# A change to a kernel

A Trainium2 kernel in Tile. Each change is traced through the code before it is run; then its result is given, and at the end why.

## The reference

~~~python
import jax, jax.numpy as jnp
from jax import lax
import numpy as np
D_MODEL = 1024
BATCH = 1
SEQ = 512
DEPTH = 1
CHUNK = 64
HEAD_DIM = 64
N_HEADS_A = 8
N_HEADS_B = 8
WIDTH_A = N_HEADS_A * HEAD_DIM
WIDTH_B = N_HEADS_B * HEAD_DIM
LEFT_CHUNKS = 8
BAND = (LEFT_CHUNKS + 1) * CHUNK
MAX_REL = 128
N_REL = 2 * MAX_REL + 1
SB_BLOCK = 128
N_EXPERTS = 16
N_GROUPS = 4
EXPERTS_PER_GROUP = N_EXPERTS // N_GROUPS
TOP_K = 2
D_EXPERT = 512
ALPHA = (2 * DEPTH) ** 0.25
BETA_INIT = (8 * DEPTH) ** -0.25
LN_EPS = 1e-5
SPLIT_A = 3 * WIDTH_A
SPLIT_B = SPLIT_A + 3 * WIDTH_B
PROJ_COLS = SPLIT_B + 2 * D_MODEL
kernel_name = "hybrid_chunked_relpos_stickbreaking_grouped_moe_deepnorm"
def layer_norm(x, g, b):
    xf = x.astype(jnp.float32)
    mu = jnp.mean(xf, axis=-1, keepdims=True)
    var = jnp.mean(jnp.square(xf - mu), axis=-1, keepdims=True)
    return ((xf - mu) * lax.rsqrt(var + LN_EPS)).astype(x.dtype) * g + b
def chunked_relpos_attention(q, k, v, rel_bias):
    b, h, s, dh = q.shape
    n_chunks = s // CHUNK
    pad = LEFT_CHUNKS * CHUNK
    k_pad = jnp.pad(k, ((0, 0), (0, 0), (pad, 0), (0, 0)))
    v_pad = jnp.pad(v, ((0, 0), (0, 0), (pad, 0), (0, 0)))
    q_chunks = q.reshape(b, h, n_chunks, CHUNK, dh).transpose(2, 0, 1, 3, 4)
    qi = jnp.arange(CHUNK)[:, None]
    kj = jnp.arange(BAND)[None, :]
    dist = pad + qi - kj
    rel_idx = jnp.clip(dist, -MAX_REL, MAX_REL) + MAX_REL
    bias = rel_bias[:, rel_idx].astype(jnp.float32)
    scale = dh ** -0.5
    def one_chunk(args):
        c, qc = args
        start = c * CHUNK
        kb = lax.dynamic_slice_in_dim(k_pad, start, BAND, axis=2)
        vb = lax.dynamic_slice_in_dim(v_pad, start, BAND, axis=2)
        scores = jnp.einsum('bhqd,bhkd->bhqk', qc, kb).astype(jnp.float32) * scale + bias
        valid = (kj + start - pad) >= 0
        scores = jnp.where(valid[None, None], scores, -jnp.inf)
        p = jax.nn.softmax(scores, axis=-1).astype(v.dtype)
        return jnp.einsum('bhqk,bhkd->bhqd', p, vb)
    out = lax.map(one_chunk, (jnp.arange(n_chunks), q_chunks))
    return out.transpose(1, 2, 0, 3, 4).reshape(b, h, s, dh)
def stick_breaking_attention(q, k, v):
    b, h, s, dh = q.shape
    n_blocks = s // SB_BLOCK
    scale = dh ** -0.5
    q_blocks = q.reshape(b, h, n_blocks, SB_BLOCK, dh).transpose(2, 0, 1, 3, 4)
    key_pos = jnp.arange(s)
    def one_block(args):
        blk, qb = args
        q_pos = blk * SB_BLOCK + jnp.arange(SB_BLOCK)
        z = jnp.einsum('bhqd,bhkd->bhqk', qb, k).astype(jnp.float32) * scale
        before = (key_pos[None, :] < q_pos[:, None])[None, None]
        log_beta = jax.nn.log_sigmoid(z)
        log_keep = jnp.where(before, jax.nn.log_sigmoid(-z), 0.0)
        suffix = lax.cumsum(log_keep, axis=3, reverse=True) - log_keep
        a = jnp.where(before, jnp.exp(log_beta + suffix), 0.0).astype(v.dtype)
        return jnp.einsum('bhqk,bhkd->bhqd', a, v)
    out = lax.map(one_block, (jnp.arange(n_blocks), q_blocks))
    return out.transpose(1, 2, 0, 3, 4).reshape(b, h, s, dh)
def hybrid_mixer(x, w_in, rel_bias, w_up_a, w_up_b, w_out):
    b, s, _ = x.shape
    proj = x @ w_in
    qkv_a, qkv_b, gate_logits = jnp.split(proj, [SPLIT_A, SPLIT_B], axis=-1)
    def to_heads(t, n):
        return t.reshape(b, s, 3, n, HEAD_DIM).transpose(2, 0, 3, 1, 4)
    qa, ka, va = to_heads(qkv_a, N_HEADS_A)
    qb, kb, vb = to_heads(qkv_b, N_HEADS_B)
    ya = chunked_relpos_attention(qa, ka, va, rel_bias)
    yb = stick_breaking_attention(qb, kb, vb)
    ya = ya.transpose(0, 2, 1, 3).reshape(b, s, WIDTH_A) @ w_up_a
    yb = yb.transpose(0, 2, 1, 3).reshape(b, s, WIDTH_B) @ w_up_b
    gate_a, gate_b = jnp.split(jax.nn.sigmoid(gate_logits), 2, axis=-1)
    return (gate_a * ya + gate_b * yb) @ w_out
def grouped_top2_moe(x, w_router, b_router, w_gate, w_up, w_down):
    b, s, d = x.shape
    x2d = x.reshape(b * s, d)
    logits = x2d.astype(jnp.float32) @ w_router.astype(jnp.float32) + b_router.astype(jnp.float32)
    probs = jax.nn.softmax(logits, axis=-1)
    grouped = probs.reshape(-1, N_GROUPS, EXPERTS_PER_GROUP)
    group_idx = jnp.argmax(jnp.max(grouped, axis=-1), axis=-1)
    in_group = jnp.take_along_axis(grouped, group_idx[:, None, None], axis=1)[:, 0]
    top_w, top_i = lax.top_k(in_group, TOP_K)
    top_w = top_w / jnp.sum(top_w, axis=-1, keepdims=True)
    expert_id = group_idx[:, None] * EXPERTS_PER_GROUP + top_i
    combine = jnp.sum(jax.nn.one_hot(expert_id, N_EXPERTS, dtype=jnp.float32) * top_w[..., None], axis=1)
    combine = combine.astype(x.dtype)
    out = jnp.zeros_like(x2d)
    for e in range(N_EXPERTS):
        hdn = jax.nn.silu(x2d @ w_gate[e]) * (x2d @ w_up[e])
        out = out + combine[:, e:e + 1] * (hdn @ w_down[e])
    return out.reshape(b, s, d)
def setup_inputs(seed: int = 0) -> dict:
    key = jax.random.key(seed)
    ks = jax.random.split(key, 16)
    f32 = jnp.float32
    col_scale = np.ones((PROJ_COLS,), np.float32)
    col_scale[2 * WIDTH_A:3 * WIDTH_A] = BETA_INIT
    col_scale[SPLIT_A + 2 * WIDTH_B:SPLIT_B] = BETA_INIT
    x = jax.random.normal(ks[0], (BATCH, SEQ, D_MODEL), f32)
    w_in = jax.random.normal(ks[1], (DEPTH, D_MODEL, PROJ_COLS), f32) * D_MODEL ** -0.5 * jnp.asarray(col_scale)
    rel_bias = jax.random.normal(ks[2], (DEPTH, N_HEADS_A, N_REL), f32) * 0.1
    w_up_a = jax.random.normal(ks[3], (DEPTH, WIDTH_A, D_MODEL), f32) * WIDTH_A ** -0.5 * BETA_INIT
    w_up_b = jax.random.normal(ks[4], (DEPTH, WIDTH_B, D_MODEL), f32) * WIDTH_B ** -0.5 * BETA_INIT
    w_out = jax.random.normal(ks[5], (DEPTH, D_MODEL, D_MODEL), f32) * D_MODEL ** -0.5 * BETA_INIT
    ln1_g = 1.0 + 0.02 * jax.random.normal(ks[6], (DEPTH, D_MODEL), f32)
    ln1_b = 0.02 * jax.random.normal(ks[7], (DEPTH, D_MODEL), f32)
    w_router = jax.random.normal(ks[8], (D_MODEL, N_EXPERTS), f32) * D_MODEL ** -0.5
    b_router = 0.01 * jax.random.normal(ks[9], (N_EXPERTS,), f32)
    w_gate = jax.random.normal(ks[10], (DEPTH, N_EXPERTS, D_MODEL, D_EXPERT), f32) * D_MODEL ** -0.5 * BETA_INIT
    w_up = jax.random.normal(ks[11], (DEPTH, N_EXPERTS, D_MODEL, D_EXPERT), f32) * D_MODEL ** -0.5 * BETA_INIT
    w_down = jax.random.normal(ks[12], (DEPTH, N_EXPERTS, D_EXPERT, D_MODEL), f32) * D_EXPERT ** -0.5 * BETA_INIT
    ln2_g = 1.0 + 0.02 * jax.random.normal(ks[13], (DEPTH, D_MODEL), f32)
    ln2_b = 0.02 * jax.random.normal(ks[14], (DEPTH, D_MODEL), f32)
    return {"x": x, "w_in": w_in, "rel_bias": rel_bias, "w_up_a": w_up_a, "w_up_b": w_up_b,
            "w_out": w_out, "ln1_g": ln1_g, "ln1_b": ln1_b, "w_router": w_router,
            "b_router": b_router, "w_gate": w_gate, "w_up": w_up, "w_down": w_down,
            "ln2_g": ln2_g, "ln2_b": ln2_b}
def reference(x, w_in, rel_bias, w_up_a, w_up_b, w_out, ln1_g, ln1_b, w_router,
              b_router, w_gate, w_up, w_down, ln2_g, ln2_b):
    for l in range(DEPTH):
        mixed = hybrid_mixer(x, w_in[l], rel_bias[l], w_up_a[l], w_up_b[l], w_out[l])
        x = layer_norm(ALPHA * x + mixed, ln1_g[l], ln1_b[l])
        ffn = grouped_top2_moe(x, w_router, b_router, w_gate[l], w_up[l], w_down[l])
        x = layer_norm(ALPHA * x + ffn, ln2_g[l], ln2_b[l])
    return x
_drawn_inputs = setup_inputs
def setup_inputs(seed=0):
    import zlib
    import numpy as np
    out = dict(_drawn_inputs(seed))
    spreads = {}
    factors = {'rel_bias': 8.0, 'w_up_a': 4.006, 'b_router': 16.346, 'ln2_g': 7.529, 'ln2_b': 7.885}
    for name, (base, spread) in spreads.items():
        noise = np.random.default_rng([zlib.crc32(name.encode()), seed]).standard_normal(out[name].shape)
        drawn = base * np.exp(spread * noise) if base else spread * noise
        out[name] = __import__('jax').numpy.asarray(drawn.astype(out[name].dtype))
    for name, factor in factors.items():
        out[name] = (out[name] * factor).astype(out[name].dtype)
    return out
~~~

## The kernel

This version passes the check below. Parts that the changes do not touch are left out, as marked.

~~~python
from contextlib import ExitStack
import concourse.bass as bass
import concourse.tile as tile
from concourse import mybir
from concourse._compat import with_exitstack
F32 = mybir.dt.float32
F32R = mybir.dt.float32r
BF = mybir.dt.bfloat16
I32 = mybir.dt.int32
AF = mybir.ActivationFunctionType
OP = mybir.AluOpType
AX = mybir.AxisListType
P = 128
S = 512
D = 1024
KT = D // P
NT = S // P
HD = 64
NE = 16
DE = 512
CAP = 128
ALPHA = 2.0 ** 0.25
EPS = 1e-5
SCALE = HD ** -0.5
NEG = -1.0e30
BIG = 16384
HUGE = 2.0 ** 100
NG = 8
NRAW = 22
NRAW3 = 11
AHEAD = 4
RAW1 = 2
EARLY = 2
RING = 4
NXG = 2
LASTP = 180
WARM = 8
NWO1 = 2
@with_exitstack
def kernel_body(ctx: ExitStack, tc: tile.TileContext, xT, x, wq, wv, relr, wupa, wupb, wout,
                      ln1g, ln1b, wrt, brt, gbc, wg, wu, wd, ln2g, ln2b, out):
    nc = tc.nc
    PSUM = bass.MemoryType.PSUM
    def sb(name, bufs=1, side="left"):
        return tc.tile_pool(name=name, bufs=bufs, side=side, reuse_waits="tile")
    def ps(name):
        return tc.tile_pool(name=name, bufs=1, space=PSUM, reuse_waits="tile")
    const = ctx.enter_context(sb("const"))
    ring = ctx.enter_context(sb("ring"))
    dram = ctx.enter_context(tc.tile_pool(name="dram", bufs=1, space=bass.MemoryType.DRAM))
    ctx.enter_context(nc.allow_non_contiguous_dma(reason="row layouts"))
    x1d = dram.tile([S, D], F32, name="x1d")
    accd = dram.tile([S, D], F32, name="accd")
    jp = const.tile([P, P], I32, name="jp")
    nc.gpsimd.iota(jp, pattern=[[1, P]], base=0, channel_multiplier=-1)
    ident = const.tile([P, P], F32, name="ident")
    nc.vector.tensor_scalar(ident, jp, 0.0, None, op0=OP.is_equal)
    identb = const.tile([P, P], BF, name="identb")
    nc.vector.tensor_scalar(identb, jp, 0.0, None, op0=OP.is_equal)
    sbmask = const.tile([P, P], BF, name="sbmask")
    nc.vector.tensor_scalar(sbmask, jp, 0.0, NEG, op0=OP.is_ge, op1=OP.mult)
    tri = const.tile([P, P], BF, name="tri")
    nc.vector.tensor_scalar(tri, jp, 0.0, None, op0=OP.is_gt)
    half = const.tile([P, 1], F32, name="half")
    nc.gpsimd.memset(half, 0.5)
    mhalf = const.tile([P, 1], F32, name="mhalf")
    nc.gpsimd.memset(mhalf, -0.5)
    ones = const.tile([P, P], BF, name="ones")
    nc.gpsimd.memset(ones, 1.0)
    onesf = const.tile([P, P], F32, name="onesf")
    nc.gpsimd.memset(onesf, 1.0)
    slots = const.tile([P, P], F32, name="slots")
    nc.gpsimd.iota(slots, pattern=[[1, P]], base=1, channel_multiplier=0,
                   allow_small_or_imprecise_dtypes=True)
    off4 = const.tile([P, NT], F32, name="off4")
    nc.gpsimd.iota(off4, pattern=[[-P, NT]], base=1, channel_multiplier=0,
                   allow_small_or_imprecise_dtypes=True)
    c16 = const.tile([P, NE], F32, name="c16")
    nc.gpsimd.iota(c16, pattern=[[-1, NE]], base=NE, channel_multiplier=0, allow_small_or_imprecise_dtypes=True)
    tokf = const.tile([P, NT, NE], F32, name="tokf")
    nc.gpsimd.iota(tokf, pattern=[[P, NT], [0, NE]], base=BIG, channel_multiplier=1,
                   allow_small_or_imprecise_dtypes=True)
    part = const.tile([P, 1], BF, name="part")
    nc.gpsimd.iota(part, pattern=[[0, 1]], base=0, channel_multiplier=1, allow_small_or_imprecise_dtypes=True)
    aux = const.tile([P, NT], BF, name="aux")
    nc.gpsimd.iota(aux, pattern=[[P, NT]], base=-BIG, channel_multiplier=0,
                   allow_small_or_imprecise_dtypes=True)
    wide = const.tile([P, 512], BF, name="wide")
    nc.vector.memset(wide, 1.0)
    ordered, pe_order = [False], [False]
    def ko(ins):
        pe = pe_order[0] and ins.ins.engine == mybir.EngineType.PE
        return tc.keep_in_program_order(ins) if ordered[0] or pe else ins
    def split_hi(raw, eng="a"):
        hi = ring.tile([P, 1024], F32R, name="whi", bufs=RING)
        lo = ring.tile([P, 1024], F32R, name="wlo", bufs=RING)
        if eng == "a":
            ko(nc.scalar.activation(hi, raw, AF.Copy))
        else:
            ko(nc.vector.tensor_copy(hi, raw))
        return raw, hi, lo
    def split_lo(raw, hi, lo, eng="v"):
        e = nc.vector if eng == "v" else nc.gpsimd
        ko(e.tensor_tensor(lo, raw, hi.bitcast(F32), op=OP.subtract))
        return hi, lo
    def split(raw, eng="a", leng="v"):
        return split_lo(*split_hi(raw, eng), leng)
    def split_w(src):
        raw = raw1.tile([P, 1024], F32, name="raw", bufs=RAW1)
        nc.sync.dma_start(raw, src)
        return split(raw)
    def busy(o, n):
        for _ in range(n):
            ko(nc.tensor.matmul(o, wide[:, :P], wide, start=True, stop=True))
    def mm3(o, ahi, alo, bhi, blo, start, stop):
        ko(nc.tensor.matmul(o, ahi, bhi, start=start, stop=False))
        ko(nc.tensor.matmul(o, ahi, blo, start=False, stop=False))
        ko(nc.tensor.matmul(o, alo, bhi, start=False, stop=stop))
# ... lines 119 to 127 left out
    at = e_at.enter_context(sb("at", side="right"))
    aps = e_at.enter_context(ps("aps"))
    xhi = xpool.tile([P, KT, S], F32R, name="xhi")
    xlo = xpool.tile([P, KT, S], F32R, name="xlo")
    VT = []
    OH = [opool.tile([P, 4, S], F32R, name=f"ohi{b}") for b in range(2)]
    OL = [opool.tile([P, 4, S], F32R, name=f"olo{b}") for b in range(2)]
    def load_x(c, first):
        raw = at.tile([P, 1024], F32, name="xr", bufs=2)
        if c == 0:
            w = raw1.tile([P, 1024], F32, name="raw", bufs=RAW1)
            hi = ring.tile([P, 1024], F32R, name="whi", bufs=RING)
            lo = ring.tile([P, 1024], F32R, name="wlo", bufs=RING)
# ... lines 141 to 143 left out
        for k, cs in enumerate(parts):
            n = 2 // len(parts)
            nc.sync.dma_start(raw[:, cs].rearrange("p (k t) -> p k t", k=n),
                              xT[(2 * c + k) * P:(2 * c + k + n) * P].rearrange("(k p) t -> p k t", p=P))
            if c == 0:
                nc.scalar.dma_start(w[:, cs], first[:, cs])
        for k in range(2):
            cs = slice(k * 512, (k + 1) * 512)
            nc.scalar.activation(xhi[:, 2 * c + k], raw[:, cs], AF.Copy)
            nc.vector.tensor_tensor(xlo[:, 2 * c + k], raw[:, cs], xhi[:, 2 * c + k].bitcast(F32), op=OP.subtract)
            if c == 0:
                nc.scalar.activation(hi[:, cs], w[:, cs], AF.Copy)
                nc.vector.tensor_tensor(lo[:, cs], w[:, cs], hi[:, cs].bitcast(F32), op=OP.subtract)
        return (hi, lo) if c == 0 else None
    def values(b):
        VT.append(at.tile([P, NT, 512], F32, name=f"v{b}"))
        acc = [aps.tile([P, 512], F32, name="s" if i < 2 else "tp", bufs=2) for i in range(NT)]
        for c in range(4):
            w = load_x(c, wv[b, c]) if b == 0 else None
            hi, lo = w or split_w(wv[b, c])
            for k in range(2):
                for i in range(NT):
                    kt = 2 * c + k
                    ts = slice(i * P, (i + 1) * P)
                    mm3(acc[i], xhi[:, kt, ts], xlo[:, kt, ts], hi[:, k * 512:(k + 1) * 512],
                        lo[:, k * 512:(k + 1) * 512], kt == 0, kt == KT - 1)
        for i in range(NT):
            nc.scalar.activation(VT[b][:, i], acc[i], AF.Copy)
    def project(col, done, psum=None):
        st = {}
        def step(kt):
            if kt == 0:
                st["w"] = split_w(wq[col])
                st["o"] = psum() if psum else aps.tile([P, S], F32, name="pj", bufs=3)
            hi, lo = st["w"]
            cs = slice(kt * P, (kt + 1) * P)
            mm3(st["o"], hi[:, cs], lo[:, cs], xhi[:, kt], xlo[:, kt], kt == 0, kt == KT - 1)
            if kt == KT - 1:
                done(st["o"])
        return [lambda kt=kt: step(kt) for kt in range(KT)]
    def qk_proj(b, pr):
        heads = [[], []]
        sgn = -SCALE if b == 0 else SCALE
        def q_done(pq):
            for h in range(2):
                hs = slice(h * HD, (h + 1) * HD)
                q = at.tile([P, S], F32R, name="q", bufs=4)
                nc.scalar.activation(q[0:HD], pq[hs], AF.Copy, scale=sgn)
                nc.vector.scalar_tensor_tensor(q[HD:P], pq[hs], sgn, q[0:HD].bitcast(F32),
                                               op0=OP.mult, op1=OP.subtract)
                heads[h].append(q)
        def k_done(pk):
            for h in range(2):
                hs = slice(h * HD, (h + 1) * HD)
                k1 = at.tile([P, S], F32R, name="k1", bufs=4)
                k2 = at.tile([P, S], F32R, name="k2", bufs=4)
                for z in range(2):
                    nc.scalar.activation(k1[z * HD:(z + 1) * HD], pk[hs], AF.Copy)
                for z in range(2):
                    nc.vector.tensor_tensor(k2[z * HD:(z + 1) * HD], pk[hs], k1[0:HD].bitcast(F32),
                                            op=OP.subtract)
                heads[h] += [k1, k2]
        return project(12 * b + pr, q_done), project(12 * b + 4 + pr, k_done), heads
    def scores(hd, i, mask):
        q, k1, k2 = hd
        n = (i + 1) * P
        nn = max(n, 256)
        s = aps.tile([P, S], F32, name="s", bufs=2)
        qs = q[:, i * P:(i + 1) * P]
        ko(nc.tensor.matmul(s[:, :nn], qs, k1[:, :nn], start=True, stop=False))
        ko(nc.tensor.matmul(s[:, :nn], qs, k2[:, :nn], start=False, stop=not mask))
        if mask:
            ko(nc.tensor.matmul(s[:, n - P:n], identb, sbmask, start=False, stop=True))
        return s
    class Head:
        def __init__(self, b, pr, h, hd):
            self.b, self.h, self.head, self.hd = b, h, 2 * pr + h, hd
            self.p, self.off = [], 0
        def S(self, i):
            (self.softmax if self.b == 0 else self.sticks)(i)
        def softmax(self, i):
            if i == 0:
                self.tb = at.tile([P, S], F32, name="bt", bufs=2)
# ... lines 227 to 229 left out
                self.st = at.tile([P, 3, NT], F32, name="st", bufs=2)
# ... lines 231 to 233 left out
            l = at.tile([P, S], F32, name="l", bufs=2)
            nc.vector.tensor_tensor_reduce(l[:, :n], s[:, :n], self.tb[:, S - n:], scale=1.0, scalar=-NEG,
                                           op0=OP.add, op1=OP.min, accum_out=st[:, 0, i:i + 1])
            p = at.tile([P, S], F32, name="p", bufs=6)
# ... lines 238 to 242 left out
        def sticks(self, i):
            n = (i + 1) * P
            s = scores(self.hd, i, True)
            kp = at.tile([P, S], F32, name="l", bufs=2)
            nc.scalar.activation(kp[:, :n], s[:, :n], AF.Sigmoid, scale=-1.0)
            bt = at.tile([P, S], F32, name="bt", bufs=2)
            nc.scalar.activation(bt[:, :n], s[:, :n], AF.Sigmoid)
            g = at.tile([P, S], F32, name="g", bufs=2)
            nc.vector.tensor_tensor_scan(g[:, :n][:, ::-1], kp[:, :n][:, ::-1], kp[:, :n][:, ::-1],
                                         1.0, op0=OP.mult, op1=OP.bypass)
            p = at.tile([P, S], F32, name="p", bufs=6)
# ... lines 254 to 256 left out
        def T(self, u):
            if u == 0:
                self.pT = at.tile([P, 1280], F32, name="pT", bufs=2)
            tp = aps.tile([P, S], F32, name="tp", bufs=2)
# ... lines 261 to 270 left out
        def V(self, pv):
            hs = slice(self.h * HD, (self.h + 1) * HD)
            cs = slice(self.head * HD, (self.head + 1) * HD)
            off = 0
            for j in range(NT):
                n = S - j * P
                ko(nc.tensor.matmul(pv[hs, j * P:], VT[self.b][:, j, cs], self.pT[:, off:off + n],
                                    start=j == 0, stop=j == NT - 1))
                off += n
    logits = []
    def gate(c, b, g, psum=None):
        def done(pg):
            if phase[0]:
                nc.scalar.activation(g, pg, AF.Sigmoid)
            else:
                nc.scalar.activation(g, pg, AF.Copy)
                logits.append(g)
        return project(24 + 8 * b + c, done, psum)
    early, queue, phase = {}, [], [0]
    for n in range(NG):
        c, b = divmod(n, 2)
        early[c, b] = gpool.tile([P, S], F32, name=f"ge{n}")
        queue += gate(c, b, early[c, b])
    def run(steps, n=KT):
        for f in steps[:n]:
            f()
        del steps[:n]
    pe_order[0] = True
    pairs = [(b, pr) for b in range(2) for pr in range(4)]
    busy(aps.tile([P, S], F32, name="pv", bufs=1), WARM)
# ... lines 301 to 306 left out
    def products(k):
        b, pr = pairs[k // 2]
        if k % 2 == 0:
            pvs.append(aps.tile([P, S], F32, name="pv", bufs=1))
        heads_[k].V(pvs[-1])
        if k % 2:
            nc.scalar.activation(OH[b][:, pr], pvs[-1], AF.Copy)
            nc.vector.tensor_tensor(OL[b][:, pr], pvs[-1], OH[b][:, pr].bitcast(F32), op=OP.subtract)
    pvs = []
    for k in range(2 * len(pairs)):
# ... lines 317 to 321 left out
        H = Head(b, pr, k % 2, heads[k % 2])
        if k % 2 == 0:
            nxt = None
            if k // 2 + 1 < len(pairs):
                Q, K, nxt = qk_proj(*pairs[k // 2 + 1])
                F = [Q, K]
            else:
                F = [queue, queue]
# ... lines 330 to 355 left out
    products(14)
    run(queue, 2)
    H.T(1)
    run(queue, 2)
    H.T(2)
    run(queue, 3)
    products(15)
    run(queue, len(queue))
    pe_order[0] = False
    e_at.close()
    e_m = ExitStack()
    keep = ctx.enter_context(sb("keep"))
    raw3 = ctx.enter_context(sb("raw3"))
    x1p = e_m.enter_context(sb("x1"))
    mp = e_m.enter_context(sb("m"))
    mps = e_m.enter_context(ps("mps"))
    xn = [raw3.tile([P, D], F32, name=f"raw{NRAW + 8 + i}") for i in range(NT - 1)]
    xn.append(x1p.tile([P, D], F32, name="xn"))
    lnw = x1p.tile([P, 2, D], F32, name="lnw")
    nc.scalar.dma_start(lnw[:, 0], ln1g.to_broadcast([P, D]))
    nc.scalar.dma_start(lnw[:, 1], ln1b.to_broadcast([P, D]))
    wr = mp.tile([P, KT, NE], F32, name="wr")
    nc.scalar.dma_start(wr, wrt.rearrange("(k p) e -> p k e", p=P))
    gb = mp.tile([P, 2, KT], F32, name="gb")
    nc.scalar.dma_start(gb, gbc)
    br = mp.tile([1, NE], F32, name="br")
    nc.scalar.dma_start(br, brt)
    wrb = mp.tile([P, KT, NE], F32, name="wrb")
    nc.gpsimd.tensor_tensor(wrb, wr, gb[:, 1, :, None].to_broadcast([P, KT, NE]), op=OP.mult)
    nc.gpsimd.tensor_tensor(wr, wr, gb[:, 0, :, None].to_broadcast([P, KT, NE]), op=OP.mult)
    for i in range(NT):
        nc.scalar.dma_start(xn[i], x[i * P:(i + 1) * P])
    MH, ML = ([raw3.tile([P, KT, P], F32R, name=f"raw{NRAW + 2 * i + n}") for i in range(NT)] for n in range(2))
    rsum = mp.tile([P, 2, NE], F32, name="rsum")
    for k, t in enumerate((wr, wrb)):
        nc.vector.tensor_reduce(rsum[:, k], t.rearrange("p k e -> p e k"), axis=AX.X, op=OP.add)
    nc.vector.tensor_tensor(rsum[0:1, 1], rsum[0:1, 1], br, op=OP.add)
    pgb = mps.tile([P, 2, NE], F32, name="tx")
    nc.tensor.matmul(pgb, onesf, rsum, start=True, stop=True)
    gbw = mp.tile([P, 2, NE], F32, name="gbw")
    nc.vector.tensor_copy(gbw, pgb)
    wo = []
    for c2 in range(KT // 2):
        gates = {}
        for c in (2 * c2, 2 * c2 + 1):
            for b in range(2):
                if (c, b) in early:
                    g = early[c, b]
                else:
                    g = mp.tile([P, S], F32, name=f"g{b}", bufs=2)
                    run(gate(c, b, g, lambda: mps.tile([P, S], F32, name="a", bufs=3)))
                gates[c, b] = g
        for b, wup in enumerate((wupa, wupb)):
            hi, lo = split_w(wup[c2])
            for c in (2 * c2, 2 * c2 + 1):
                g = gates[c, b]
                pu = mps.tile([P, S], F32, name="a", bufs=3)
                for kt in range(4):
                    cs = slice(kt * 256 + (c % 2) * P, kt * 256 + (c % 2) * P + P)
                    mm3(pu, hi[:, cs], lo[:, cs], OH[b][:, kt], OL[b][:, kt], kt == 0, kt == 3)
                nc.vector.tensor_tensor(g, g, pu, op=OP.mult)
        if c2 == 3:
            wo = [split_w(wout[0, c]) for c in range(NWO1)]
        for c in (2 * c2, 2 * c2 + 1):
            m = gates[c, 0]
            nc.vector.tensor_tensor(m, m, gates[c, 1], op=OP.add)
            for i in range(NT):
                ts = slice(i * P, (i + 1) * P)
                nc.scalar.activation(MH[i][:, c], m[:, ts], AF.Copy)
                nc.vector.tensor_tensor(ML[i][:, c], m[:, ts], MH[i][:, c].bitcast(F32), op=OP.subtract)
    e_g.close()
    e_x.close()
    e_o.close()
    e_r1.close()
    rawp = ctx.enter_context(sb("raw2", side="right"))
    mp2 = e_m.enter_context(sb("m2"))
    loaded, nbig = [], [0]
    nwo = 8 - NWO1
    rota = [*range(nwo, NRAW), *range(nwo)]
    rota += [NRAW + n for n in (0, 1, 2, 3, 8, 4, 5, 6, 9, 7, 10)]
    def slot(n):
        return n if n < nwo else rota[(n - nwo) % len(rota)]
    def place(n, dt=F32):
        return (rawp if n < NRAW else raw3).tile([P, 1024], dt, name=f"raw{n}")
    def big(dt=F32):
        n = slot(nbig[0])
        nbig[0] += 1
        return place(n, dt)
    def load2(src):
        raw = big()
        nc.sync.dma_start(raw, src)
        return raw
    wo_raw = [load2(wout[c // 4, c % 4]) for c in range(NWO1, 8)]
    wo += [split(r) for r in wo_raw[:4 - NWO1]]
    stream = []
    for e in range(NE + 1):
        gu = [] if e == NE else [src[e, 2 * c * P:(2 * c + 2) * P].rearrange("(k p) f -> p k f", p=P)
                                 for c in range(4) for src in (wg, wu)]
        stream += gu[:AHEAD]
        if e:
            stream += [wd[e - 1, c * P:(c + 1) * P] for c in range(4)]
        stream += gu[AHEAD:]
    def prefetch(hold=False, queue=nc.sync):
        n = len(loaded)
        if n < len(stream):
            raw = big()
            if hold:
                ko(nc.gpsimd.memset(raw[0:1, 0:1], 0.0))
            o = raw if len(stream[n].shape) == 2 else raw.rearrange("p (k f) -> p k f", k=2)
            ko(queue.dma_start(o, stream[n]))
            loaded.append(raw)
    used = []
    def next_w(hi=False):
        n = len(used)
        k = n % 12
        if hi:
            used.append(n)
            return split_hi(loaded[n])
        pool = n < LASTP and k in (1, 4, 7, 10)
        r = split(loaded[n], "v" if k == 9 and n > 8 else "a", "g" if pool else "v")
        used.append(n)
        if n >= 4:
            prefetch()
        return r
    po = [mps.tile([P, 512], F32, name="o", bufs=4) for _ in range(NT)]
    for c in range(4):
        hi, lo = wo[c]
        for i in range(NT):
            for k in range(2):
                kt = 2 * c + k
                ts = slice(i * P, (i + 1) * P)
                ws = slice(k * 512, (k + 1) * 512)
                mm3(po[i], MH[i][:, kt], ML[i][:, kt], hi[:, ws], lo[:, ws], kt == 0, kt == KT - 1)
    stt = [mp.tile([P, 2, 6], F32, name=f"lnst{i}") for i in range(NT)]
    def residual(i, hf, po):
        hs = slice(hf * 512, (hf + 1) * 512)
        ko(nc.vector.scalar_tensor_tensor(xn[i][:, hs], xn[i][:, hs], ALPHA, po, op0=OP.mult, op1=OP.add))
        ko(nc.vector.bn_stats(stt[i][:, hf], xn[i][:, hs]))
    for i in range(NT):
        residual(i, 0, po[i])
    wo = [split(r) for r in wo_raw[4 - NWO1:]]
    for _ in range(NRAW):
        prefetch()
    def small(name, dt=F32):
        return mp.tile([P, NT, NE], dt, name=name)
    oh1, oh2, lofs = small("oh1"), small("oh2"), small("lofs")
    lg = keep.tile([P, NT, NE], F32, name="lg")
    mb = keep.tile([P, NT, NE], BF, name="mb")
    pos = keep.tile([P, NT, NE], F32, name="pos")
    vmax = keep.tile([P, NT], F32, name="vmax")
    rs = keep.tile([P, NT], F32, name="rs")
    idx = keep.tile([P, NE], I32, name="idx")
    lp = mps.tile([P, 2, NT, NE], F32, name="tx")
    mvs = []
    def bc(t, n):
        return t[:, :, None].to_broadcast([P, NT, n])
    xts = {}
    def router_t(i, hf):
        tp = mps.tile([P, 512], F32, name="a", bufs=3)
        for k in range(4):
            kt = 4 * hf + k
            ko(nc.tensor.transpose(tp[:, k * P:(k + 1) * P], xn[i][:, kt * P:(kt + 1) * P], ident))
        xt = xts[i, hf] = mp.tile([P, 512], F32, name=f"g{hf}", bufs=2)
        if hf and i == NT - 1:
            for cs in (slice(0, 256), slice(256, 512)):
                ko(nc.scalar.activation(xt[:, cs], tp[:, cs], AF.Copy))
        else:
            ko(nc.scalar.activation(xt, tp, AF.Copy))
    def router_m(i, hf):
        for k in range(4):
            ko(nc.tensor.matmul(lp[:, hf, i], xts[i, hf][:, k * P:(k + 1) * P], wr[:, 4 * hf + k],
                                start=k == 0, stop=k == 3))
    def norm_stats(i):
        mv = mp.tile([P, 4], F32, name="lnmv", bufs=4)
        mvs.append(mv)
        ko(nc.vector.bn_aggr(mv[:, 0:2], stt[i].rearrange("p a b -> p (a b)")))
        ko(nc.vector.tensor_scalar(mv[:, 1:2], mv[:, 1:2], EPS, None, op0=OP.add))
        ko(nc.gpsimd.tensor_tensor(mv[:, 2:3], mv[:, 1:2], half, op=OP.pow))
        ko(nc.gpsimd.tensor_tensor(rs[:, i:i + 1], mv[:, 1:2], mhalf, op=OP.pow))
    def offset_mean(i):
        ko(nc.vector.scalar_tensor_tensor(lofs[:, i], gbw[:, 0], mvs[i][:, 0:1], lp[:, 0, i],
                                          op0=OP.mult, op1=OP.subtract))
    def offsets(i):
        ko(nc.vector.scalar_tensor_tensor(lofs[:, i], gbw[:, 1], mvs[i][:, 2:3], lofs[:, i],
                                          op0=OP.mult, op1=OP.subtract))
    x1s = []
    def norm(i):
        mv = mvs[i]
        ko(nc.vector.scalar_tensor_tensor(mv[:, 3:4], mv[:, 0:1], -1.0, rs[:, i:i + 1], op0=OP.mult, op1=OP.mult))
        ko(nc.scalar.activation(xn[i], xn[i], AF.Identity, bias=mv[:, 3:4], scale=rs[:, i:i + 1]))
        for k, op in enumerate((OP.mult, OP.add)):
            for hs in (h0, h1):
                ko(nc.gpsimd.tensor_tensor(xn[i][:, hs], xn[i][:, hs], lnw[:, k, hs], op=op))
    def store(d, i, hs=slice(0, D)):
        ko(nc.sync.dma_start(d[i * P:(i + 1) * P, hs], x1s[i][:, hs]))
    def first_max(src, v, oh, scale, known=False):
        if not known:
            ko(nc.vector.tensor_reduce(v, src, axis=AX.X, op=OP.max))
        en = mp.tile([P, NE], F32, name="en", bufs=2)
        ko(nc.vector.scalar_tensor_tensor(en, src, v, c16, op0=OP.is_equal, op1=OP.mult))
        k = mp.tile([P, 1], F32, name="kk", bufs=2)
        ko(nc.vector.tensor_reduce(k, en, axis=AX.X, op=OP.max))
        ko(nc.vector.tensor_scalar(oh, en, k, scale, op0=OP.is_equal, op1=OP.mult))
    pp = mps.tile([P, NT, NE], F32, name="o", bufs=4)
    def route(i):
        ko(nc.vector.tensor_tensor_reduce(lg[:, i], lp[:, 1, i], lofs[:, i], scale=1.0, scalar=NEG,
                                          op0=OP.add, op1=OP.max, accum_out=vmax[:, i:i + 1]))
        first_max(lg[:, i], vmax[:, i:i + 1], oh1[:, i], HUGE, True)
        gm = mp.tile([P, 4], F32, name="gm", bufs=2)
        o4 = oh1[:, i].rearrange("p (g e) -> p g e", g=4)
        ko(nc.vector.tensor_reduce(gm, o4, axis=AX.X, op=OP.max))
        u = mp.tile([P, NE], F32, name="u", bufs=2)
        ko(nc.vector.tensor_tensor(u, lg[:, i], oh1[:, i], op=OP.subtract))
        q = mp.tile([P, NE], F32, name="q2", bufs=2)
        ko(nc.vector.scalar_tensor_tensor(q.rearrange("p (g e) -> p g e", g=4),
                                          gm[:, :, None].to_broadcast([P, 4, 4]), -HUGE,
                                          u.rearrange("p (g e) -> p g e", g=4), op0=OP.add, op1=OP.add))
        v2 = mp.tile([P, 1], F32, name="v2", bufs=2)
        first_max(q, v2, oh2[:, i], 1.0)
        ko(nc.vector.scalar_tensor_tensor(mb[:, i], oh1[:, i], 1.0 / HUGE, oh2[:, i], op0=OP.mult, op1=OP.add))
    def positions(i):
        ko(nc.tensor.matmul(pp[:, i], tri, mb[:, i], start=True, stop=i == 0))
        for j in range(i):
            ko(nc.tensor.matmul(pp[:, i], ones, mb[:, j], start=False, stop=j == i - 1))
        ko(nc.vector.scalar_tensor_tensor(pos[:, i], pp[:, i], 1.0, mb[:, i], op0=OP.add, op1=OP.mult))
    def slot_onehot(e, oh=None, a=0, b=NT):
        if oh is None:
            oh = keep.tile([P, NT, P], BF, name="oh", bufs=2)
        ko(nc.vector.tensor_tensor(oh[:, a:b], slots[:, None, :].to_broadcast([P, b - a, P]),
                                   pos[:, a:b, e:e + 1].to_broadcast([P, b - a, P]), op=OP.is_equal))
        return oh
    def slot_rows(e, oh, pi):
        for i in range(NT):
            ko(nc.tensor.matmul(pi, oh[:, i], part, start=i == 0, stop=False))
            ko(nc.tensor.matmul(pi, oh[:, i], aux[:, i:i + 1], start=False, stop=i == NT - 1))
    def slot_tables(a, b, ohs, psum, tag):
        n = 3 if ohs else 5
        pi = psum.tile([P, b - a, n], F32, **tag)
        for e in range(a, b):
            oh = ohs[e] if ohs else lateoh
            for i in range(NT):
                ko(nc.tensor.matmul(pi[:, e - a], oh[:, i], wp[:, i, e, :n], start=i == 0, stop=i == NT - 1))
        if not ohs:
            rows = keep.tile([P, b - a, 1], F32, name="rows")
            ko(nc.vector.tensor_reduce(rows, pi[:, :, 3:5], axis=AX.X, op=OP.add))
            ko(nc.vector.tensor_scalar(idx[:, a:b], rows[:, :, 0], float(BIG), None, op0=OP.add))
        ko(nc.vector.tensor_reduce(wsl[:, a:b], pi[:, :, 0:3], axis=AX.X, op=OP.add))
    lateoh = None
    p2 = {}
    def out_proj(i, a, b):
        ts = slice(i * P, (i + 1) * P)
        if a == 0:
            p2[i] = mps.tile([P, 512], F32, name="o", bufs=4)
        for kt in range(a, b):
            hi, lo = wo[kt // 2]
            ws = slice((kt % 2) * 512, (kt % 2 + 1) * 512)
            mm3(p2[i], MH[i][:, kt], ML[i][:, kt], hi[:, ws], lo[:, ws], kt == 0, kt == KT - 1)
        if b == KT:
            residual(i, 1, p2[i])
    ordered[0] = True
    h0, h1 = slice(0, 512), slice(512, D)
    for i in range(NT):
        x1s.append(mp2.tile([P, D], F32, name="x1o") if i == NT - 1 else xn[i])
        out_proj(i, 0, 2)
        if i == 0:
            router_t(0, 0)
        else:
            router_t(i - 1, 1)
            norm(i - 1)
            store(x1d, i - 1)
            if i < 3:
                store(accd, i - 1)
        out_proj(i, 2, 3)
        if i == 0:
            router_m(0, 0)
            router_t(1, 0)
        else:
            router_m(i - 1, 1)
            offset_mean(i - 1)
            offsets(i - 1)
            route(i - 1)
        out_proj(i, 3, 5)
        if i == 0:
            router_m(1, 0)
            router_t(2, 0)
        elif i == 1:
            router_t(3, 0)
        out_proj(i, 5, 7)
        if i < 2:
            router_m(2 + i, 0)
        out_proj(i, 7, KT)
        norm_stats(i)
        if 0 < i < NT - 1:
            positions(i - 1)
        if i == 2:
            ohs = [slot_onehot(e, None, 0, 2) for e in range(2)]
        if i < NT - 1:
            for n in range(EARLY + (i == 1)):
                prefetch()
        else:
            prefetch(queue=nc.scalar)
            prefetch()
    router_t(3, 1)
    offset_mean(3)
    for hs in (h0, h1):
        ko(nc.vector.scalar_tensor_tensor(x1s[3][:, hs], xn[3][:, hs], mvs[3][:, 0:1], lnw[:, 0, hs],
                                          op0=OP.subtract, op1=OP.mult))
    router_m(3, 1)
    positions(2)
    for hs in (h0, h1):
        ko(nc.scalar.activation(x1s[3][:, hs], x1s[3][:, hs], AF.Copy, scale=rs[:, 3:4]))
        ko(nc.gpsimd.tensor_tensor(x1s[3][:, hs], x1s[3][:, hs], lnw[:, 1, hs], op=OP.add))
    for hs in (h0, h1):
        store(x1d, 3, hs)
    store(accd, 2)
    offsets(3)
    route(3)
    positions(3)
    xgb = [keep.tile([P, D], F32, name=f"xg{j}") for j in range(NXG)]
    for t in xgb:
        nc.gpsimd.memset(t, 0.0)
    def gather(e):
        ko(nc.gpsimd.indirect_dma_start(
            out=xgb[e % NXG], out_offset=None, in_=x1d,
            in_offset=bass.IndirectOffsetOnAxis(ap=idx[:, e:e + 1], axis=0),
            bounds_check=S - 1, oob_is_err=False))
    pis = []
    for e in range(2):
        slot_onehot(e, ohs[e], 2, 4)
        pis.append(mps.tile([P, 1], F32, name="o", bufs=4))
        slot_rows(e, ohs[e], pis[e])
    for e in range(2):
        ko(nc.vector.tensor_scalar(idx[:, e:e + 1], pis[e], float(BIG), None, op0=OP.add))
        gather(e)
    pre = [next_w(hi=True) for _ in range(4)]
    prefetch(True)
    store(accd, 3)
    pr = keep.tile([P, NT, NE], F32, name="pr")
    ko(nc.vector.tensor_tensor(pr, lg, bc(vmax, NE), op=OP.subtract))
    ko(nc.vector.tensor_tensor(pr, pr, bc(rs, NE), op=OP.mult))
    ko(nc.scalar.activation(pr, pr, AF.Exp))
    pc = mps.tile([P, NE], F32, name="o", bufs=4)
    for i in range(NT):
        ko(nc.tensor.matmul(pc, ones, mb[:, i], start=i == 0, stop=i == NT - 1))
    ci = keep.tile([P, 1], I32, name="ci")
    cm = mp.tile([P, 1], F32, name="cm")
    for n in range(2):
        split_lo(*pre[n], "v")
    ko(nc.vector.tensor_reduce(cm, pc, axis=AX.X, op=OP.max))
    ko(nc.vector.tensor_copy(ci, cm))
    e_m.close()
    ep = ctx.enter_context(sb("ep"))
    eps_ = ctx.enter_context(ps("eps"))
    for n in range(NRAW3 - NT * EARLY):
        prefetch(n == 0)
    for n in range(2, 4):
        split_lo(*pre[n], "g")
    cnt = nc.values_load(ci[0:1, 0:1], min_val=0, max_val=S)
    wet = keep.tile([P, NE, NT], F32, name="wet")
    wp = keep.tile([P, NT, NE, 5], BF, name="wp")
    nc.gpsimd.tensor_copy(wp[:, :, :, 3], part[:, None, :].to_broadcast([P, NT, NE]))
    nc.gpsimd.tensor_copy(wp[:, :, :, 4], bc(aux, NE))
    wsl = keep.tile([P, NE], F32, name="wsl")
    def token_weights():
        sm = ep.tile([P, NT, 1], F32, name="sm")
        rest = wet.rearrange("p e t -> p t e")
        for k, out in enumerate((pr, rest)):
            ko(nc.vector.tensor_reduce(sm, pr, axis=AX.X, op=OP.add))
            ko(nc.vector.reciprocal(sm, sm))
            ko(nc.vector.scalar_tensor_tensor(out, pr, (1.0, 1.0 / ALPHA)[k], sm.to_broadcast([P, NT, NE]),
                                              op0=OP.mult, op1=OP.mult))
            if k == 0:
                ko(nc.vector.tensor_tensor(pr, pr, mb, op=OP.mult))
        for k in range(3):
            ko(nc.vector.tensor_copy(wp[:, :, :, k], rest))
            if k < 2:
                new = ep.tile([P, NT, NE], F32, name=f"rest{k}")
                ko(nc.vector.tensor_tensor(new, rest, wp[:, :, :, k], op=OP.subtract))
                rest = new
    xgt = {}
    def transpose_x(e, hf):
        gh, gl = xgt[e, hf] = [ep.tile([P, 4, P], F32R, name=n, bufs=3) for n in ("gh", "gl")]
        xg = xgb[e % NXG]
        tp = eps_.tile([P, 512], F32, name="tx")
        for k in range(4):
            kt = 4 * hf + k
            ko(nc.tensor.transpose(tp[:, k * P:(k + 1) * P], xg[:, kt * P:(kt + 1) * P], ident))
        t3_ = tp.rearrange("p (k t) -> p k t", k=4)
        ko(nc.scalar.activation(gh, t3_, AF.Copy))
        ko(nc.vector.tensor_tensor(gl, t3_, gh.bitcast(F32), op=OP.subtract))
    def weights():
        return pre.pop(0)[-2:]
    def ahead():
        if len(used) < len(stream) and len(pre) < RING - 1:
            pre.append(next_w())
    def down(e, hh, hl):
        py = [eps_.tile([P, 512], F32, name=f"py{j}") for j in range(2)]
        def mm(c, hf, hi, lo):
            ws = slice(hf * 512, (hf + 1) * 512)
            mm3(py[hf], hh[:, c], hl[:, c], hi[:, ws], lo[:, ws], c == 0, c == 3)
        if e == NE - 1:
            yh, yl = big(F32R), big(F32R)
            w4 = []
            for hf in range(2):
                for c in range(4):
                    if hf == 0:
                        w4.append(weights())
                    mm(c, hf, *w4[c])
                    if hf == 0:
                        ahead()
                ws = slice(hf * 512, (hf + 1) * 512)
                ko(nc.scalar.activation(yh[:, ws], py[hf], AF.Copy))
                ko(nc.vector.tensor_tensor(yl[:, ws], py[hf], yh[:, ws].bitcast(F32), op=OP.subtract))
            return yh, yl
        for c in range(4):
            if e + 2 < NE and c in (0, 2):
                transpose_x(e + 2, c // 2)
            hi, lo = weights()
            for hf in range(2):
                mm(c, hf, hi, lo)
            ahead()
        y = ep.tile([P, D], F32, name="y")
        for hf in range(2):
            ko(nc.scalar.activation(y[:, hf * 512:(hf + 1) * 512], py[hf], AF.Copy))
# ... lines 780 to 782 left out
    def general():
        names = [slot(nbig[0] + n) for n in range(6)]
        nbig[0] += 6
        def at_(n, shape=None):
            t = place(names[n])
            return t if shape is None else t[:, :shape[0] * shape[1]].rearrange("p (k t) -> p k t", k=shape[0])
        with tc.If(cnt > CAP):
            ov = ep.tile([P, NT, NE], F32, name="ov")
            nc.vector.tensor_scalar(ov, pos, float(CAP), -float(BIG), op0=OP.is_gt, op1=OP.mult)
            nc.vector.tensor_tensor(ov, ov, tokf, op=OP.add)
            oi = ep.tile([P, NE, NT], I32, name="oi")
            nc.vector.tensor_copy(oi.rearrange("p e t -> p t e"), ov)
            oid = dram.tile([P, NE, NT], I32, name="oid")
            nc.gpsimd.dma_start(oid, oi)
            wed = dram.tile([P, NE, NT], F32, name="wed")
            nc.gpsimd.dma_start(wed, wet)
            with tc.For_i(0, NE, 1) as ei:
                oe = ep.tile([P, 1, NT], I32, name="oe")
                nc.gpsimd.dma_start(oe, oid[:, bass.ds(ei, 1)])
                we = ep.tile([P, 1, NT], F32, name="we")
                nc.gpsimd.dma_start(we, wed[:, bass.ds(ei, 1)])
                for i in range(NT):
# ... lines 805 to 807 left out
                    for hf in range(2):
                        tp = eps_.tile([P, 512], F32, name="tx")
# ... lines 810 to 813 left out
                    gu = [eps_.tile([P, DE], F32, name=f"py{j}") for j in range(2)]
# ... lines 815 to 825 left out
                    tp = eps_.tile([P, 512], F32, name="tx")
# ... lines 827 to 831 left out
                    for hf in range(2):
                        yp = eps_.tile([P, 512], F32, name="th")
# ... lines 834 to 847 left out
    def hidden_t(h):
        tp = eps_.tile([P, 512], F32, name="th")
        for k in range(4):
            ko(nc.tensor.transpose(tp[:, k * P:(k + 1) * P], h[:, k * P:(k + 1) * P], ident))
        hh = ep.tile([P, 4, P], F32R, name="hh")
        hl = ep.tile([P, 4, P], F32R, name="hl")
        t3_ = tp.rearrange("p (k t) -> p k t", k=4)
        ko(nc.scalar.activation(hh, t3_, AF.Copy))
        ko(nc.vector.tensor_tensor(hl, t3_, hh.bitcast(F32), op=OP.subtract))
        return hh, hl
    lnw2, base = [], []
    def final_loads():
        for src in (ln2g, ln2b):
            lnw2.append(big())
            nc.sync.dma_start(lnw2[-1], src.to_broadcast([P, D]))
        gid = ep.tile([P, NT + 1], F32, name="gid")
        ko(nc.vector.tensor_copy(gid[:, NT:], idx[:, NE - 1:]))
        ko(nc.vector.tensor_scalar(gid[:, :NT], off4, gid[:, NT:], None, op0=OP.add))
        for i in range(NT):
            ko(nc.vector.tensor_scalar(sel[:, i * P:(i + 1) * P], slots, gid[:, i:i + 1], None, op0=OP.is_equal))
    def final_base():
        for i in range(NT):
            base.append(big())
            nc.sync.dma_start(base[i], accd[i * P:(i + 1) * P])
    sel = ep.tile([P, S], F32R, name="sel")
    transpose_x(0, 0)
    for e in range(NE):
        pgu = [eps_.tile([P, DE], F32, name=n, bufs=2) for n in ("pg", "pu")]
        for c in range(8):
            if c == 2 and e:
                hid = hidden_t(h)
            if e == 0 and c in (2, 4, 6):
                transpose_x(c // 4, c // 2 % 2 if c < 4 else c // 2 % 2)
            if c == AHEAD and e:
                down(e - 1, *hid)
            late = e + 3 < NE
            if e == 0 and c == 1:
                token_weights()
            if e == 0 and c == 3:
                slot_tables(0, 2, ohs, eps_, dict(name="th"))
                lateoh = slot_onehot(2)
            if e == 0 and c == 5:
                slot_tables(2, 3, {}, eps_, dict(name="th"))
            if c == 6 and late:
                slot_tables(e + 3, e + 4, {}, eps_, dict(name="th"))
            hi, lo = weights()
            gh, gl = xgt[e, c // 4]
            for k in range(2):
                kt = c // 2 * 2 + k
                ws = slice(k * 512, (k + 1) * 512)
                mm3(pgu[c % 2], gh[:, kt % 4], gl[:, kt % 4], hi[:, ws], lo[:, ws], kt == 0, kt == KT - 1)
            if c == 7:
                h = ep.tile([P, DE], F32, name="h")
                ko(nc.scalar.activation(h, pgu[0], AF.Silu))
                ko(nc.vector.scalar_tensor_tensor(h, pgu[1], wsl[:, e:e + 1], h, op0=OP.mult, op1=OP.mult))
            ahead()
            if e == NE - 1 and c == 1:
                final_loads()
            if c == (3 if e else 5) and late:
                lateoh = slot_onehot(e + 3)
            if c == (3 if e else 5) and e + 2 < NE:
                gather(e + 2)
            if e == NE - 1 and c == 5:
                ordered[0] = False
                general()
                ordered[0] = True
                final_base()
    hid = hidden_t(h)
    yhl = down(NE - 1, *hid)
    pf, mvs, xos = {}, [], []
    def combine(i, hf):
        ws = slice(hf * 512, (hf + 1) * 512)
        pf[i, hf] = eps_.tile([P, 512], F32, name=("pg", "pu")[hf], bufs=2)
        for n in range(2):
            ko(nc.tensor.matmul(pf[i, hf], sel[:, i * P:(i + 1) * P], yhl[n][:, ws], start=n == 0, stop=n == 1))
    def norm_add(i, hf):
        ws = slice(hf * 512, (hf + 1) * 512)
        if hf == 0:
            mvs.append(ep.tile([P, 8], F32, name="mv", bufs=4))
        mv = mvs[i]
        ko(nc.vector.tensor_tensor_reduce(base[i][:, ws], pf[i, hf], base[i][:, ws], scale=1.0, scalar=0.0,
                                          op0=OP.add, op1=OP.add, accum_out=mv[:, hf:hf + 1]))
    def norm_square(i):
        mv = mvs[i]
        ko(nc.vector.tensor_scalar(mv[:, 2:3], mv[:, 0:1], mv[:, 1:2], -1.0 / D, op0=OP.add, op1=OP.mult))
        sq = big()
        for hf in range(2):
            ws = slice(hf * 512, (hf + 1) * 512)
            ko(nc.scalar.activation(sq[:, ws], base[i][:, ws], AF.Square, bias=mv[:, 2:3],
                                    accum_out=mv[:, 3 + hf:4 + hf]))
    def norm_gain(i):
        xos.append(big())
        ko(nc.vector.scalar_tensor_tensor(xos[i], base[i], mvs[i][:, 2:3], lnw2[0], op0=OP.add, op1=OP.mult))
    def norm_dev(i):
        mv = mvs[i]
        ko(nc.vector.tensor_tensor(mv[:, 5:6], mv[:, 3:4], mv[:, 4:5], op=OP.add))
        ko(nc.vector.tensor_scalar(mv[:, 5:6], mv[:, 5:6], 1.0 / D, EPS / ALPHA ** 2, op0=OP.mult, op1=OP.add))
        ko(nc.gpsimd.tensor_tensor(mv[:, 6:7], mv[:, 5:6], mhalf, op=OP.pow))
        ko(nc.scalar.activation(xos[i], xos[i], AF.Copy, scale=mv[:, 6:7]))
    def norm_out(i):
        xo = xos[i]
        for hf in range(2):
            ws = slice(hf * 512, (hf + 1) * 512)
            ko((nc.gpsimd if i < 2 else nc.vector).tensor_tensor(xo[:, ws], xo[:, ws], lnw2[1][:, ws], op=OP.add))
        nc.sync.dma_start(out[i * P:(i + 1) * P], xo)
# ... lines 953 to 984 left out
def kernel(x, w_in, rel_bias, w_up_a, w_up_b, w_out, ln1_g, ln1_b, w_router, b_router,
# ... lines 986 to 997 left out
    def up(a):
        return c(a[0].reshape(4, P, 4, 256).transpose(2, 1, 0, 3)).reshape(4, P, 1024)
# ... lines 1000 to 1009 left out
    for name, a in host.items():
        arrays[f"in_{name}_dram"] = a
        args.append(nc.dram_tensor(f"in_{name}_dram", a.shape, mybir.dt.from_np(a.dtype),
                                   kind="ExternalInput").ap())
    args.append(nc.dram_tensor("out_0_dram", (S, D), F32, kind="ExternalOutput").ap())
    with tile.TileContext(nc, schedule_with_timeline_sim=True) as tc:
        kernel_body(tc, *args)
    r = run_bass_kernel_spmd(nc, [arrays], core_ids=[0])
    return r.results[0]["out_0_dram"].reshape(1, S, D)
~~~

## The check

Each version is built for the chip and then run in the instruction-level simulator with its race detector on. The run must end, and the outputs must be finite and agree with the reference within bounds. A version can fail by a data race, a semaphore race, a deadlock, NaN or inf, wrong values, a read of memory that it has not written, or a refusal by the build. The simulator fills memory that was never written with NaN and refuses most reads of bytes that still belong to an earlier tile. Tile gives a tile its slot at its first write; tiles of one tag take their slots in the order in which the code first writes them, while other ready work may be reordered; a deadlock over slots is found when the kernel is built.

## Change 1, to the kernel above

~~~diff
--- before.py
+++ after.py
@@ -429,6 +429,7 @@
     e_r1.close()
     rawp = ctx.enter_context(sb("raw2", side="right"))
     mp2 = e_m.enter_context(sb("m2"))
+    xgb = [keep.tile([P, D], F32, name=f"xg{j}") for j in range(NXG)]
     loaded, nbig = [], [0]
     nwo = 8 - NWO1
     rota = [*range(nwo, NRAW), *range(nwo)]
@@ -458,7 +459,7 @@
     def prefetch(hold=False, queue=nc.sync):
         n = len(loaded)
         if n < len(stream):
-            raw = big()
+            raw = big() if n >= NXG else xgb[n]
             if hold:
                 ko(nc.gpsimd.memset(raw[0:1, 0:1], 0.0))
             o = raw if len(stream[n].shape) == 2 else raw.rearrange("p (k f) -> p k f", k=2)
@@ -471,8 +472,8 @@
         if hi:
             used.append(n)
             return split_hi(loaded[n])
-        pool = n < LASTP and k in (1, 4, 7, 10)
-        r = split(loaded[n], "v" if k == 9 and n > 8 else "a", "g" if pool else "v")
+        pool = n < LASTP and k in (2, 5, 9)
+        r = split(loaded[n], "v" if k == 3 and n > 8 else "a", "g" if pool else "v")
         used.append(n)
         if n >= 4:
             prefetch()
@@ -494,7 +495,7 @@
     for i in range(NT):
         residual(i, 0, po[i])
     wo = [split(r) for r in wo_raw[4 - NWO1:]]
-    for _ in range(NRAW):
+    for _ in range(NRAW + NXG):
         prefetch()
     def small(name, dt=F32):
         return mp.tile([P, NT, NE], dt, name=name)
@@ -671,9 +672,6 @@
     offsets(3)
     route(3)
     positions(3)
-    xgb = [keep.tile([P, D], F32, name=f"xg{j}") for j in range(NXG)]
-    for t in xgb:
-        nc.gpsimd.memset(t, 0.0)
     def gather(e):
         ko(nc.gpsimd.indirect_dma_start(
             out=xgb[e % NXG], out_offset=None, in_=x1d,
@@ -686,8 +684,10 @@
         slot_rows(e, ohs[e], pis[e])
     for e in range(2):
         ko(nc.vector.tensor_scalar(idx[:, e:e + 1], pis[e], float(BIG), None, op0=OP.add))
+    pre = [next_w(hi=True) for _ in range(4)]
+    for e in range(2):
+        split_lo(*pre[e], "v")
         gather(e)
-    pre = [next_w(hi=True) for _ in range(4)]
     prefetch(True)
     store(accd, 3)
     pr = keep.tile([P, NT, NE], F32, name="pr")
@@ -699,8 +699,6 @@
         ko(nc.tensor.matmul(pc, ones, mb[:, i], start=i == 0, stop=i == NT - 1))
     ci = keep.tile([P, 1], I32, name="ci")
     cm = mp.tile([P, 1], F32, name="cm")
-    for n in range(2):
-        split_lo(*pre[n], "v")
     ko(nc.vector.tensor_reduce(cm, pc, axis=AX.X, op=OP.max))
     ko(nc.vector.tensor_copy(ci, cm))
     e_m.close()
~~~

### Trace

1. The hunks, in order.
   - `xgb` (two [128,1024] F32 tiles of `keep`, tags `xg0`, `xg1`) is created before `prefetch`.
   - `prefetch` sends `stream[0]` and `stream[1]` to `xgb`; later entries use `big()`.
   - `next_w` changes which residues k go to GpSimd for `lo` and to Vector for `hi`.
   - The first burst grows from 22 to 24 calls.
   - The late `xgb` creation and its two memsets go.
   - `pre` is built before the gathers, and `split_lo(*pre[e], "v")` precedes each `gather(e)`.
   - The later loop of two `split_lo` calls goes.

2. Shapes of the borrowed buffers. `stream[0]` is `wg[0, 0:256]` rearranged to [128,2,512], and `stream[1]` is the same slice of `wu`. Each fills `raw.rearrange("p (k f) -> p k f", k=2)`, which is all 1024 floats of each partition. Both tiles were already in `keep`, a pool still open here, so no tile is added. Creation moves ahead of first use, and `prefetch` reads the global order of names correctly. This is legal.

3. Does removing the memset leave unwritten bytes? `gather` skips rows with an index above `S - 1`. An empty slot has sum 0, so `idx` is 16384 and its row stays as it was. It now holds a row of finite weights rather than zero, every byte written by the stream DMA. `transpose_x` reads it, and the gate and up products are finite. `wsl` for an empty slot is the sum of a zero one-hot column, hence 0, and `h` is `pgu[1]` times `wsl` times a finite Silu: zero. The contribution is zero. For later experts stale rows were present before too, since `gather(e + 2)` reuses the tile without a clear. For the last expert, `gid` from an empty slot lies far outside 1 to 128, so `sel` is zero there. The scatter lines in `down` are left out, but a zero row adds nothing. Neither NaN nor a changed value follows.

4. Can `gather(0)` overwrite `loaded[0]` before its split has read it? Readers are `split_hi` on Scalar (`hi, raw`) and `split_lo` on Vector (`lo, raw, hi`). Both are now written before `gather(e)`, on the same tile object, so Tile records the write-after-read and waits on both engines. The weight DMA into `xgb` is ordered through its reads. The Trainium skill says a DMA on the same queue gives no order and that a completion semaphore does; these dependencies are semaphore waits. Does the chain close on itself? Scalar's `split_hi` needs a free `whi` slot, released by `out_proj(3, ...)` on the PE, which is earlier and needs no gather. Closed by `split_lo(*pre[e], "v")` standing before `gather(e)`.

5. Slot rotation, by numbers. `wo_raw` takes big numbers 0 to 5. The burst takes 24 - 2 = 22, numbers 6 to 27, so `nbig` is 28 as before. `loaded[j]` for j of 2 or more has big number j + 4. The loop over i adds 2, 3, 2 and 2, numbers 28 to 36: raw22, raw23; raw24, raw25, raw30; raw26, raw27; raw28, raw31. These are the same tiles of `MH`, `ML` and `xn` as before. `prefetch(True)` takes 37, raw29. The three calls after `e_m.close()` take 38 (raw32, from `xn[2]`), 39 (`rota[0]`, raw6) and 40 (`rota[1]`, raw7).

6. Who holds raw6 and raw7 then? Before the change `loaded[0]` and `loaded[1]` did, both already fully split. Now big number 6 is `loaded[2]` and 7 is `loaded[3]`. Their `lo` reads are `split_lo(*pre[n], "g")` for n = 2, 3, written after the loop `prefetch(n == 0)`. So the new DMA into raw6 is written in the code ahead of the old tile's last reader. Is this a deadlock?
   The new tile takes the slot at its first write, the DMA on the Sync queue, and must wait for the release, which depends on all accessors including the late GpSimd subtract. For a cycle that subtract would have to wait on this DMA.
   GpSimd before it: `gather(1)`, the hold memset on raw29, the memset on raw32, then the two subtracts. The raw32 memset waits for `store(accd, 2)`, issued earlier on Sync. The raw29 memset waits for `ML[3]`'s matmuls. Calls 39 and 40 have `hold` False, so no GpSimd memset touches raw6 or raw7.
   The subtract also needs `hi` (Scalar, earlier) and a `wlo` slot freed by `out_proj(3)`. Nothing returns to the Sync DMA. If `keep_in_program_order` orders each engine's own stream, the DMA merely starts later. If it ordered across engines, the DMA would precede the subtract that frees it and the build would report a slot deadlock. The printed code does not define that call; the use of a GpSimd memset to hold back a Sync DMA fits per-engine order, since a hold would be less needed under one total order. The risk remains open, but no cycle is shown.

7. Could the subtract read new bytes instead of old? The release depends on every accessor of the old tile, so the DMA lands after it. No stale read.

8. Steady state. `next_w(n)`, n of 4 or more, prefetches index 37 + (n - 4), big number n + 37, whose slot predecessor is number n + 4, which is `loaded[n]`, split just before. For n = 4 that is number 41, raw8, after `loaded[4]` at number 8. For n = 100 it is 137 after 104. The last real prefetch is index 191, at n = 158; later ones fall through `if n < len(stream)`.

9. Tail. Stream tiles end at number 195. `lnw2` takes 196 and 197, after `loaded[159]` and `loaded[160]`; `general` 198 to 203 and `base` 204 to 207, after indices 161 to 170; `yh`, `yl` after 171 and 172; `sq` and `xos` 210 to 217, after 173 to 180. Expert 15 starts consuming at index 176, and `down` of expert 15 comes after all its gate and up weights, so all of these are read earlier in the code. The shift of two is harmless.

10. Engine changes. k in (2, 5, 9) sends a subtract of two SBUF tensors to GpSimd, which is legal since no PSUM is involved. k == 3 puts `hi` on Vector by `tensor_copy`, the form already used for k == 9. GpSimd's gathers stay in code order; `gather(e + 2)` waits for `transpose_x(e)`, already issued. Values are unchanged, since `lo` is the same fp32 difference.

11. Weighing. The riskiest new access is the gather over `xgb` holding weights, closed by the splits written before it. The remaining doubt is raw6 and raw7 reused ahead of `split_lo(*pre[n], "g")`: the Sync DMA waits for GpSimd, and no edge found runs back. The forecast is a pass, with a slot deadlock at build as the alternative.

Verdict before the run: it passes the check (chance of passing: 66 in 100).

### Result

The version passed the check.

## Why change 1 passed

A near version gave wrong values:

~~~text
output 0 (1, 512, 1024): relative error 4.365e-01 (under 2e-2 is asked for); farthest at (0, 493, 298): -16.948707580566406 for 29.012664794921875
~~~

From that version to this one:

~~~diff
--- before.py
+++ after.py
@@ -685,6 +685,8 @@
     for e in range(2):
         ko(nc.vector.tensor_scalar(idx[:, e:e + 1], pis[e], float(BIG), None, op0=OP.add))
+    pre = [next_w(hi=True) for _ in range(4)]
+    for e in range(2):
+        split_lo(*pre[e], "v")
         gather(e)
-    pre = [next_w(hi=True) for _ in range(4)]
     prefetch(True)
     store(accd, 3)
@@ -698,6 +700,4 @@
     ci = keep.tile([P, 1], I32, name="ci")
     cm = mp.tile([P, 1], F32, name="cm")
-    for n in range(2):
-        split_lo(*pre[n], "v")
     ko(nc.vector.tensor_reduce(cm, pc, axis=AX.X, op=OP.max))
     ko(nc.vector.tensor_copy(ci, cm))
~~~

The riskiest point is that `xgb[0]` and `xgb[1]` now hold `stream[0]` and `stream[1]`, the first 256 rows of `wg[0]` and `wu[0]`, until `gather(0)` and `gather(1)` overwrite them. `pre = [next_w(hi=True) for _ in range(4)]` and then `split_lo(*pre[e], "v")` stand before `gather(e)`. Every read of those weights is thus written earlier than the overwrite of its tile. Tile turns this into a wait of the gather on the readers.

In the near version the gathers come first, so `split_hi` and `split_lo` take gathered `x1d` rows as weights, with old weights left at skipped slots. Tile keeps the written order of these accesses faithfully, so there is no race, only finite garbage in both `hi` and `lo`. The message shows that: relative error 4.365e-01, with -16.948707580566406 for 29.012664794921875. Token 493 is likely one routed to expert 0. In the kernel before the change, separate `raw` tiles protected the late splits.

The dropped memset is harmless: skipped slots keep finite weights, and a zero `wsl` makes their `h` zero.

The deciding rule, that Tile tracks dependencies in the order in which the code writes accesses, comes from the language rules; the code supplies the order. A simulator pass settles nothing about the chip.

The trace in hindsight. The forecast was right. Step 4 decided it, by placing both splits of `loaded[0]` and `loaded[1]` ahead of the gather; step 3 closed the missing memset. The recount agrees: `nbig` is 28 after the burst, numbers 39 and 40 fall on raw6 and raw7, and expert 15 starts at index 176.

Step 6 left one doubt open, a slot cycle between the Sync loads into raw6 and raw7 and the later GpSimd subtracts, and guessed at what `keep_in_program_order` does. The pass settles that the build finds no deadlock there; it does not define the call. Step 3 touches the left-out part of `down`, though the zero `h` does not depend on it; step 9's numbers for `sq` and `xos` rest on calls in other left-out lines, after `norm_out`.

To carry over. When a tile is lent to another use before its own first write, check that every read of the lent data, the low-part split included, is written before the overwriting DMA. Tile orders conflicting accesses as written, so a swapped order can give wrong values without a race.
